# A change to a kernel

A Trainium2 kernel in raw Bass. Each change is traced through the code before it is run; then its result is given, and at the end why.

## The inputs

From the reference program:

~~~python
D_MODEL = 1024
BATCH = 1
SEQ = 512
DEPTH = 2
D_FF = 4 * D_MODEL
NORM_EPS = 1e-6
N_EVEN = (DEPTH + 1) // 2
N_ODD = DEPTH // 2
GDN_HEADS = 8
GDN_HEAD_DIM = 64
GDN_WIDTH = GDN_HEADS * GDN_HEAD_DIM
GDN_CONV = 4
GDN_CHUNK = 64
SC_WIDTH = D_MODEL - GDN_WIDTH
SC_CONV = 3
EVEN_IN = 4 * GDN_WIDTH + 2 * GDN_HEADS + 3 * SC_WIDTH
NSA_HEADS = 16
NSA_HEAD_DIM = D_MODEL // NSA_HEADS
NSA_KV_GROUPS = 4
NSA_HPG = NSA_HEADS // NSA_KV_GROUPS
NSA_KV_WIDTH = NSA_KV_GROUPS * NSA_HEAD_DIM
CMP_BLOCK = 32
CMP_STRIDE = 16
CMP_HIDDEN = 256
SEL_BLOCK = 64
N_SELECT = 16
WINDOW = 512
Q_BLOCK = 128
ODD_IN = NSA_HEADS * NSA_HEAD_DIM + 6 * NSA_KV_WIDTH + 3 * NSA_HEADS
ROPE_THETA = 500000.0
ROPE_DIM = NSA_HEAD_DIM // 4
N_HEADS = D_MODEL // 128
QK_NOPE_DIM = 64
QK_ROPE_DIM = 32
QK_HEAD_DIM = QK_NOPE_DIM + QK_ROPE_DIM
V_HEAD_DIM = 64
ATTN_WIDTH = N_HEADS * V_HEAD_DIM
Q_LORA_RANK = D_MODEL // 4
KV_LORA_RANK = D_MODEL // 4
ROPE_THETA_2 = 10000.0
N_BRANCHES = 2
def setup_inputs(seed=0):
    out = dict(first_inputs(seed))
    for name, value in second_inputs(seed + 1).items():
        if name != "x":
            out[name + "_2"] = value
    return out
def setup_inputs(seed=0):
    import zlib
    import numpy as np
    out = dict(_drawn_inputs(seed))
    spreads = {}
    factors = {'mix_norm': 4.146,
     'mlp_norm': 5.125,
     'final_norm': 5.281,
     'ev_o_norm': 8.0,
     'od_cmp_pos': 3.553,
     'norm_g_2': 4.035,
     'q_latent_g_2': 8.0,
     'kv_latent_g_2': 8.0,
     'w_uq_2': 3.502,
     'q_head_g_2': 8.0,
     'k_head_g_2': 8.0,
     'b_merge_2': 7.545}
    for name, (base, spread) in spreads.items():
        noise = np.random.default_rng([zlib.crc32(name.encode()), seed]).standard_normal(out[name].shape)
        drawn = base * np.exp(spread * noise) if base else spread * noise
        out[name] = jnp.asarray(drawn.astype(out[name].dtype))
    for name, factor in factors.items():
        out[name] = (out[name] * factor).astype(out[name].dtype)
    return out
~~~

## The kernel

This version passes the check below. Parts that the changes do not touch are left out, as marked.

~~~python
import numpy as np
from concourse import mybir
F32 = mybir.dt.float32
F32R = mybir.dt.float32r
BF16 = mybir.dt.bfloat16
ACT = mybir.ActivationFunctionType
ALU = mybir.AluOpType
AX = mybir.AxisListType.X
P = 128
T = 512
D = 1024
KT = D // P
NT = T // P
FF_PARTS = 4
RING = 3
TILES = 8
# ... lines 17 to 20 left out
N_CMP = T // 16
KC_ROW = (T + 16) // 2
MLA_H, MLA_QK, MLA_NOPE, MLA_ROPE = 8, 96, 64, 32
FG = 4
FK = T // 2 // P
ROPE_SWAP = np.roll(np.arange(MLA_ROPE), MLA_ROPE // 2)
# ... lines 27 to 32 left out
def columns(widths):
    at, out = 0, {}
# ... lines 35 to 43 left out
PARAMS, PARAMS_N = columns([
# ... lines 45 to 48 left out
def rope_rows(theta, rot, base, width):
    f4 = np.float32
    half = rot // 2
    inv = (f4(theta) ** (-np.arange(half, dtype=f4) / f4(half))).astype(f4)
    ang = np.arange(T, dtype=f4)[None, :] * inv[:, None]
    cos, sin, part = np.ones((P, T), f4), np.zeros((P, T), f4), np.zeros((P, P), f4)
# ... lines 55 to 63 left out
def constant_arrays():
# ... lines 65 to 70 left out
    phase0 = np.concatenate([
        (i // 64 == j // 64).astype(f4), (j <= i).astype(f4), np.where(i >= j, f4(0), f4(NEG)),
        pair_row.reshape(P, -1)], 1)
    cos, sin, rot = rope_rows(500000.0, NSA_D // 4, 0, NSA_D)
    t = np.arange(T).reshape(NT, P).T[:, :, None]
    c = np.arange(N_CMP)[None, None, :]
    cmp_mask = np.where((c * 16 + 31 <= t) & (c < N_CMP - 1), f4(0), f4(NEG)).reshape(P, -1)
    phase1 = np.concatenate([np.where(i <= j, f4(0), f4(NEG)), cmp_mask, rot, cos, sin], 1)
    cos, sin, _ = rope_rows(10000.0, MLA_ROPE, MLA_NOPE, P)
    half = MLA_ROPE // 2
    cos[MLA_QK:MLA_QK + half], cos[MLA_QK + half:] = -sin[MLA_NOPE:MLA_NOPE + half], sin[MLA_NOPE + half:MLA_QK]
    ang = 2 * np.pi * (np.arange(P)[:, None] * np.arange(P)[None, :] % P) / P
    norm = 1.0 / np.sqrt(T * P)
    phase2 = np.concatenate([np.cos(ang) * norm, -np.sin(ang) * norm, cos, (i // 64 == j // 64).astype(f4)], 1)
    out = [common, phase0, phase1, phase2]
    return [np.ascontiguousarray(a.astype(f4)) for a in out]
def stream_of(inp):
    blocks = []
    def pad(w, cols):
        return np.pad(w, ((0, 0), (0, cols - w.shape[1])))
    def add(tiles):
        tiles = list(tiles)
        assert len(tiles) % TILES == 0
        for n in range(0, len(tiles), TILES):
            blocks.append(np.concatenate(tiles[n:n + TILES], 1))
    def out_major(w):
# ... lines 97 to 102 stand in the diff
            add(out_major(up[:, q * D:(q + 1) * D]))
            add(out_major(down[q * D:(q + 1) * D]))
# ... lines 105 to 111 stand in the diff
        for first in (2064 + 512, 2064 + 1024, 2064):
            add(out_major(w[:, first + m * P:first + (m + 1) * P]))
    w = inp["ev_w_out"][0]
    add(out_major(w[512:]))
    add(out_major(w[:512]))
    mlp(0)
    w = inp["od_w_in"][0]
# ... lines 119 to 125 stand in the diff
    add(out_major(inp["od_w_out"][0][order]))
    mlp(1)
    ang = 2 * np.pi * (np.arange(T)[:, None] * np.arange(T)[None, :] % T) / T
    dft_even, dft_odd = np.cos(ang).astype(np.float32), np.sin(ang).astype(np.float32)
    dft_odd[0] = dft_even[T // 2]
# ... lines 131 to 139 stand in the diff
        add(out_major(np.concatenate([uq, uq[:, :, MLA_NOPE + ROPE_SWAP]], 2).reshape(256, MLA_H * P)))
        add(in_major(ukv[:, :, 1].reshape(256, 512)))
        add(out_major(za))
        add(out_major(zf))
        add(b for k in range(FK) for part in (dft_even, dft_odd) for b in in_major(part[k * P:(k + 1) * P]))
        pa, pf = out_major(inp["w_attn_proj_2"][l]), out_major(inp["w_fourier_proj_2"][l])
        for m in range(KT):
            add(out_major(ga[:, m * P:(m + 1) * P]))
            add(out_major(gf[:, m * P:(m + 1) * P]))
            add(pa[4 * m:4 * m + 4] + pf[4 * m:4 * m + 4])
        add(out_major(inp["w_out_2"][l]))
    return np.ascontiguousarray(np.stack(blocks))
def parameter_array(inp):
    out = np.zeros((P, PARAMS_N), np.float32)
    def put(name, a, n=0):
        at = PARAMS[name][0] + n
        out[:a.shape[0], at:at + a.shape[1]] = a
    def tiles(v):
        return v.reshape(-1, P).T
# ... lines 159 to 163 left out
    put("conv", inp["ev_qkv_conv"][0].reshape(4, 12, P).transpose(2, 1, 0).reshape(P, 48))
    put("sc_conv", inp["ev_sc_conv"][0].reshape(3, 4, P).transpose(2, 1, 0).reshape(P, 12))
# ... lines 166 to 187 left out
AB_ROWS = 40
# ... lines 189 to 213 left out
    if key[0] in ("kk1", "kk2", "qk"):
        return [(key[0], 2 * key[1] + s) for s in range(2)]
    if key[0] in ("y5", "d5"):
# ... lines 217 to 221 left out
def plan_core():
    block, bank, split, beside, early = {}, {}, {}, {}, set()
    uses, fills, turn, at = [0] * 8, [0] * 8, [0, 0], 0
# ... lines 225 to 227 left out
        take(key, b, key in early or pool == 1 and key[0] not in ("lat", "hs2", "kpe"))
    def take(key, b, announced=True):
# ... lines 230 to 235 left out
    def gemm(keys, blocks, pool=0, apart=False):
        nonlocal at
        if apart:
            early.update(keys[:-1])
        for key in keys:
            block[key] = (at, at + blocks - 1)
            use(key, pool)
        at += blocks
# ... lines 244 to 246 left out
        for key in keys:
# ... lines 248 to 310 left out
        for key in keys:
# ... lines 312 to 320 left out
    for l in range(LAYERS2):
# ... lines 322 to 326 left out
        for which in (1, 0):
# ... lines 328 to 349 left out
        gemm([("f", l, g) for g in range(FG)], FK)
        splits(*[("of", l, g) for g in range(FG)])
        for m in range(KT):
            each("ga", l, m, n=1)
            each("gf", l, m, n=1)
            gemm([("ya2", l, m), ("yf2", l, m)], 1, apart=True)
            splits(("m", l, m))
        each("out2", l, n=KT)
    return block, bank, split, beside, early, at
class Core:
    pass
def place(nc, c):
    at = (nc.sbuf_base + 63) // 64 * 64
    top = nc.sbuf_usable_end
    def put(name, shape, offset, dtype=F32):
        size = (4 * int(np.prod(shape[1:])) + 31) // 32 * 32
        assert offset + size <= top, (name, offset + size - top)
# ... lines 367 to 374 stand in the diff
    c.tiny, at = put("tiny", [P, 64], at)
    c.norm, at = put("norm", [P, 2, T], at)
    at_rstd = at
    c.XT, _ = put("XT", [P, 2, T], at)
    c.rstd, at = put("rstd", [P, 2, T], at)
    c.sq, at = put("sq", [P, 2, T], at)
    at = (at + 63) // 64 * 64
    phase = at
    at += 4 * PHASE_N
    at = (at + 63) // 64 * 64
# ... lines 385 to 388 left out
    h, a, local = tail, tail + 32768, at
    c.h_hi, _ = put("h_hi", [P, KT, T], h, F32R)
    c.h_lo, _ = put("h_lo", [P, KT, T], h + 16384, F32R)
# ... lines 392 to 415 left out
    c.e_row, o = put("e_row", [P, T], o)
# ... lines 417 to 421 left out
    c.S, o = put("S", [P, 4, P], h)
# ... lines 423 to 432 left out
    c.gate_row, o = put("gate_row", [P, T], o)
    c.gate, o = put("gate", [P, NT, 48], o)
# ... lines 435 to 466 left out
    c.head_t, _ = put("head_t", [P, 2, T], a + 16384)
# ... lines 468 to 476 left out
    c.kpe, _ = put("kpe", [P, T], a + 8192 + 4096)
# ... lines 478 to 481 left out
def add_semaphores(nc, ctx, c):
    def sem(name):
        return ctx.enter_context(nc.semaphore(name))
    c.raw_loaded = [sem(f"raw_loaded_{i}") for i in range(RING)]
# ... lines 486 to 495 left out
    c.w_lo_ready = sem("w_lo_ready")
    c.block_used = sem("block_used")
# ... lines 498 to 500 left out
    c.vector_step = sem("vector_step")
# ... lines 502 to 511 left out
    c.gate_ready = sem("gate_ready")
# ... lines 513 to 550 left out
def program_tensor(pe, nc, c, block, bank, split, beside, early):
    mm = nc.tensor.matmul
    ident, ones = c.common[:, 0:P], c.common[:, P:2 * P]
    sums = [0]
    def claim(key):
        b, n, _ = bank[key]
        if n:
            pe.wait_ge(c.bank_read[b], n)
        return c.psum[b]
    def claim_pair(key):
# ... lines 561 to 565 left out
        return c.pairs[b // 2]
    def fill(key):
        return c.bank_filled[bank[key][0]]
    def read(key):
        b, n, _ = bank[key]
        pe.wait_ge(c.bank_read[b], n + 1)
    def three(out, w_hi, w_lo, x_hi, x_lo, first, last):
        mm(out, w_hi, x_lo, start=first, stop=False)
        mm(out, w_lo, x_hi, start=False, stop=False)
        return mm(out, w_hi, x_hi, start=False, stop=last)
    def gemm(key, x_hi, x_lo, tile0=0, needs=None, cols=T, view=None, beside=None):
        out = claim(key)[:, 0:cols]
        if view:
            out = view(out)
        for k in range(len(x_hi)):
            b, t = block[key][0] + (tile0 + k) // TILES, (tile0 + k) % TILES
            if k == 0 or t == 0:
                pe.wait_ge(c.w_lo_ready, b + 1)
            if needs:
                needs(k)
            w = slice(t * P, t * P + P)
            ins = three(out, c.w_hi[:, b % RING, w], c.w_lo[:, b % RING, w], x_hi[k], x_lo[k],
                        k == 0, k == len(x_hi) - 1)
            if t == TILES - 1:
                ins.then_inc(c.block_used, 1)
            elif key in early and k == len(x_hi) - 1:
# ... lines 592 to 597 stand in the diff
        for k in range(n_in):
            b, half = first + k // 2, k % 2
            if half == 0:
                pe.wait_ge(c.w_lo_ready, b + 1)
            if needs:
                needs(k)
            w = slice(half * T, half * T + T)
            for tt in range(NT):
                t = slice(tt * P, tt * P + P)
                ins = three(outs[tt][:, :], x_hi[:, k, t], x_lo[:, k, t], c.w_hi[:, b % RING, w], c.w_lo[:, b % RING, w],
                            k == 0, k == n_in - 1)
            if half:
                ins.then_inc(c.block_used, 1)
            if beside:
                beside(k)
    def sum_squares(key, over, n=1, rows=P):
        out = claim(key)
        for k in range(n):
            i = sums[0]
            pe.wait_ge(c.sq_ready, i + 1)
            mm(out[0:rows, :], over, c.sq[0:rows, i % 2, :], start=k == 0, stop=k == n - 1).then_inc(c.sq_used, 1)
            sums[0] += 1
    def norm_sum(n):
        i = NORMS.index(n)
        out = claim(("ssq", n))
        pe.wait_ge(c.norm_sum, (i + 1) * (KT - 1))
        mm(out[:, :], ones, c.norm[:, i % 2, :], start=True, stop=True).then_inc(fill(("ssq", n)), 1)
    def tiles(t, n=KT, first=0):
        return [t[:, first + k, :] for k in range(n)]
    def parted(*key, first=0):
        return lambda k: pe.wait_ge(c.split_lo, split[(*key, first + k)] + 1)
    h_hi, h_lo = tiles(c.h_hi), tiles(c.h_lo)
    a_hi, a_lo = tiles(c.a_hi), tiles(c.a_lo)
    def mlp(layer):
        n = 2 * layer + 1
        for q in range(FF_PARTS):
            for m in range(KT):
                gemm(("up", layer, q, m), h_hi, h_lo, needs=parted("h", n) if q == m == 0 else None)
                if q == m == 0:
# ... lines 637 to 643 stand in the diff
    pe.wait_ge(c.phase0_loaded, 16)
    chunks = [slice(ch * P, ch * P + P) for ch in range(NT)]
    pair = [slice(64 * s, 64 * s + 64) for s in range(2)]
    low, high = pair
    AT = [(c.AT0, c.AT1)[h // 4][:, h % 4, :] for h in range(GDN_H)]
    def gates(key):
        out = claim(key)
        if key[0] == "gT":
            pe.wait_ge(c.g_ready, 1)
            for ch in range(NT):
                ins = nc.tensor.transpose(out[:, AB_ROWS * ch:AB_ROWS * ch + AB_ROWS], c.ab_row[0:AB_ROWS, chunks[ch]],
                                          ident[0:AB_ROWS, 0:AB_ROWS])
        elif key[0] == "gc":
            read(("gT",))
            ins = mm(out[:, 0:32], k0["triu"], c.tok[:, 0, :], start=True, stop=True)
        elif key[0] == "gl":
            read(("gc",))
            ins = mm(out[:, 0:32], ident[:, P - 1:P].to_broadcast([P, P]), c.tok[:, 2, :], start=True, stop=True)
# ... lines 662 to 664 left out
        elif key[0] == "gcb":
# ... lines 666 to 668 left out
            mm(out[:, :], ident[0:8, h:h + 1].to_broadcast([8, P]), c.gc_row[0:8, :], start=True, stop=False)
# ... lines 670 to 773 left out
        gemm(tile, h_hi, h_lo, beside=beside_tile(t))
# ... lines 775 to 801 left out
    for ch in range(1, NT):
# ... lines 803 to 806 left out
        out = claim(("ws", ch))
        for p in range(4):
            ins = mm(out[:, p * P:p * P + P], c.wT[:, p, t], c.S[:, p, :], start=True, stop=True)
        ins.then_inc(fill(("ws", ch)), 1)
        out = claim(("o", ch))
        for p in range(4):
            mm(out[:, p * P:p * P + P], c.S[:, p, :], c.qkv[:, p, t], start=p == 0, stop=False, skip_group_check=True)
# ... lines 814 to 818 left out
        step_out(ch)
    short_half(NT)
    sum_squares(("on", NT - 1), k0["blk64"])
    for m in range(NT + 1, KT):
        short_half(m)
    def solved(k):
        pe.wait_ge(c.split_lo, split[("ya", NT - 1)] + 1)
# ... lines 826 to 832 stand in the diff
            gemm((name, i), h_hi, h_lo)
    for kv in range(2):
        parted("kc", kv)(1)
        for m in range(2):
            rows = [[t[:, kv, :, pp:pp + 8 * (N_CMP - 1) + 1:8] for pp in range(16)] for t in (c.kc_hi, c.kc_lo)]
            gemm(("cmp1", kv, m), rows[0], rows[1], cols=5 * N_CMP,
                 view=lambda o: o.rearrange("p (g c) -> p g c", g=5))
    out = claim(("rcol",))
    pe.wait_ge(c.norm_ready, NORMS.index(2) + 1)
    for tt in range(NT):
        ins = mm(out[:, tt:tt + 1], c.norm[0:1, NORMS.index(2) % 2, tt * P:tt * P + P], ones[0:1, 0:1], start=True, stop=True)
    ins.then_inc(fill(("rcol",)), 1)
    out = claim(("gateT",))
    pe.wait_ge(c.gate_ready, 1)
    for tt in range(NT):
        ins = nc.tensor.transpose(out[:, 48 * tt:48 * tt + 48], c.gate_row[0:48, tt * P:tt * P + P], ident[0:48, 0:48])
    ins.then_inc(fill(("gateT",)), 1)
    gemm(("ks", 0), h_hi, h_lo)
    pa = {n: c.params[:, a:a + w] for n, (a, w) in PARAMS.items()}
    out = claim(("kcb",))
    read(("cmp1", 0, 0))
    read(("cmp1", 0, 1))
    for k in range(2):
        ins = mm(out[:, 0:P], pa["cmp_k_w2"][:, k * P:k * P + P], c.hid_k[:, k, :], start=k == 0, stop=k == 1)
# ... lines 857 to 874 left out
    def partners(i):
# ... lines 876 to 878 left out
        mm(out[:, :], k1["rot"], src, start=True, stop=True).then_inc(fill(("rope", i)), 1)
# ... lines 880 to 906 left out
    for i in range(len(NSA_ITEMS) + 3):
# ... lines 908 to 923 left out
        if i >= 3:
            n = i - 3
            j, qt, br = NSA_ITEMS[n]
            if qt == br == 0:
                outs[j] = claim(("o1", j))
                for s, o_rows in enumerate(halves_of):
                    r = slice(32 * ((2 * j + s) % 4), 32 * ((2 * j + s) % 4) + 32)
                    mm(outs[j][o_rows, :], c.vcb[r, 2 * (j // 4) + s, :], c.pcT[r, j // 2, :], start=True, stop=False)
            read(("t1", n))
            for kt in range(qt + 1):
                for s, o_rows in enumerate(halves_of):
                    v0 = br * 256 + (2 * (j // 4) + s) * 64
                    ins = mm(outs[j][o_rows, qt * P:qt * P + P], c.v[:, kt, v0:v0 + 64], c.probT[:, n % 4, s, kt * P:kt * P + P],
                             start=False, stop=br == 1 and kt == qt == NT - 1)
            if br == 1 and qt == NT - 1:
                ins.then_inc(c.attn_out, 1)
    for m in range(KT):
        gemm(("out", 1, m), a_hi, a_lo, needs=(lambda k: read(("o1", k))) if m == 0 else None)
    mlp(1)
    k2 = {n: c.phase2[:, a:a + w] for n, (a, w) in PHASE2.items()}
# ... lines 944 to 949 stand in the diff
                if l == 0 and name == "cq" and i == 1:
                    norm_sum(4)
                if name == "uf" and i == 1:
                    for which in (1, 0):
                        sum_squares(("lat", l, which), ones, 2)
        rope_rows_in = slice(MLA_NOPE, MLA_QK)
        out = claim(("hs2", l, "rope"))
        pe.wait_ge(c.sq_ready, sums[0] + 1)
        mm(out[:, :], ones[rope_rows_in, :], c.sq[rope_rows_in, sums[0] % 2, :], start=True, stop=True).then_inc(c.sq_used, 1)
        sums[0] += 1
        cn_hi, cn_lo = tiles(c.cn_hi, 4), tiles(c.cn_lo, 4)
        for i in range(4):
            gemm(("kn", l, i), cn_hi[2:4], cn_lo[2:4], tile0=2 * i, needs=parted("cn", l, first=2) if i == 0 else None)
        if l == 0:
            pe.wait_ge(c.phase2_loaded, 16)
        for h in range(MLA_H):
            gemm(("uq", l, h), cn_hi[0:2], cn_lo[0:2], tile0=2 * (h % 4), needs=parted("cn", l) if h == 0 else None)
# ... lines 967 to 969 left out
        for z in range(8):
            gemm((("za", "zf")[z // 4], l, z % 4), h_hi, h_lo)
            for h in {1: range(4), 3: range(4, 8)}.get(z, ()):
                sum_squares(("hs2", l, "q", h), ones[0:MLA_QK, 0:MLA_QK], rows=MLA_QK)
# ... lines 974 to 1023 left out
        for k in range(FK):
            pe.wait_ge(c.w_lo_ready, first + k + 1)
# ... lines 1026 to 1031 left out
            ins.then_inc(c.block_used, 1)
# ... lines 1033 to 1047 left out
    key = {1: ("out", 0, k), 2: ("down", 0, FF_PARTS - 1, k), 3: ("out", 1, k), "final": ("down", 1, FF_PARTS - 1, k),
           5: ("out2", 0, k)}[n]
# ... lines 1050 to 1053 left out
def program_scalar(act, nc, c, block, bank, split, early, n_blocks):
# ... lines 1055 to 1060 left out
    def weights(upto):
        while count["w"] <= min(upto, n_blocks - 1):
            b = count["w"]
            act.wait_ge(c.raw_loaded[b % RING], 16 * (b // RING + 1))
            if b >= RING:
                act.wait_ge(c.block_used, b - RING + 1)
            f(c.w_hi[:, b % RING, :], c.raw[:, b % RING, :], ACT.Copy).then_inc(c.w_hi_ready, 1)
            count["w"] += 1
    def product(key):
        weights(block[key][1] + 2)
        if key in early:
            return filled(key)
        act.wait_ge(c.block_used, block[key][1] + 1)
        return c.psum[bank[key][0]]
# ... lines 1075 to 1078 left out
    def read(key):
        b, n, _ = bank[key]
        act.wait_ge(c.bank_read[b], n + 1)
    def release(key):
        return c.bank_read[bank[key][0]]
    def step(ins):
        ins.then_inc(c.scalar_step, 1)
        count["step"] += 1
        act.wait_ge(c.scalar_step, count["step"])
# ... lines 1088 to 1092 left out
    def square(src, rows=P):
        i = count["sq"]
        f(square_buffer(i, c.sq_used, i + 1)[0:rows, :], src, ACT.Square).then_inc(c.sq_ready, 1)
        count["sq"] += 1
    def log_mean(dst, key, width, n=1, rows=P):
        count["used"] += n
        act.wait_ge(c.sq_used, count["used"])
        f(dst, c.psum[bank[key][0]][0:rows, :], ACT.Ln, bias=eps[0:rows, :], scale=1.0 / width).then_inc(release(key), 1)
    def rstds(keys, width, n=1):
        outs = [c.rstd[:, (count["rstd"] + i) % 2, :] for i in range(len(keys))]
        for key, out in zip(keys, outs):
            log_mean(out, key, width, n)
        for key, out in zip(keys, outs):
# ... lines 1106 to 1108 left out
    def hi(key, dst, after=None):
        if after:
            read(after)
        elif key in source:
            act.wait_ge(c.split_src, source[key] + 1)
        f(dst, c.stage[:, split[key] % 3, :], ACT.Copy).then_inc(c.split_hi, 1)
    def norm_tile(n, k, split_too=True):
        slot = NORMS.index(n) % 2
        x_final(act, c, bank, n, k)
        if k == 0:
            dst = c.norm[:, slot, :]
        else:
            i = count["norm_sq"]
            dst = square_buffer(i, c.norm_sum, i + 1)
            count["norm_sq"] += 1
        f(dst, c.x[:, k, :], ACT.Square).then_inc(c.norm_sq, 1)
# ... lines 1125 to 1127 left out
    def norm_root(n):
        out = c.norm[:, NORMS.index(n) % 2, :]
        f(out, filled(("ssq", n))[:, :], ACT.Ln, bias=eps, scale=1.0 / D).then_inc(release(("ssq", n)), 1)
# ... lines 1131 to 1166 left out
    ab = slice(0, AB_ROWS)
# ... lines 1168 to 1170 left out
    f(c.e_row[ab, :], c.e_row[ab, :], ACT.Ln, bias=c.common[ab, P:P + 1]).then_inc(c.g_ln_ready, 1)
# ... lines 1172 to 1183 left out
    def beside_tile(t):
        for k in range(KT):
            for key in BESIDE.get((t, k), ()):
                if key[0] == "gcb":
                    h = key[1]
                    dst, out = (c.AT0, c.AT1)[h // 4][:, h % 4, :], filled(key)
# ... lines 1190 to 1195 left out
                elif key[0] == "y5":
                    for a in range(2):
                        odd, part = slice(64 * a + 32, 64 * a + 64), (*key, a)
                        f(c.Y5[odd, :], filled(part)[odd, 0:256], ACT.Copy, scale=-1.0).then_inc(release(part), 1)
                elif key[0] == "d5":
                    part = (*key, 1)
                    f(c.XT[64:96, :, :].rearrange("p s (n e) -> p (s n) e", n=NT)[:, :, 96:128],
                      filled(part)[64:96, 0:256].rearrange("p (n e) -> p n e", n=8), ACT.Copy).then_inc(release(part), 1)
# ... lines 1204 to 1212 left out
    def inverses_back(p):
# ... lines 1214 to 1218 left out
        for b in range(4):
            dst = c.XT[32 * b:32 * b + 32, :, :].rearrange("p s (n e) -> p (s n) e", n=NT)[:, :, 32 * b:32 * b + 32]
            act.dma_start(dst, inv_t[b, :, 8 * p:8 * p + 8, :]).then_inc(c.inv_back, 16)
# ... lines 1222 to 1265 left out
        key, cols = ("ya", ch), slice(ch * P, ch * P + P)
# ... lines 1267 to 1290 left out
    f(c.gate_row[0:48, :], c.gate_row[0:48, :], ACT.Sigmoid).then_inc(c.gate_ready, 1)
# ... lines 1292 to 1304 left out
    for kv in range(2):
        for m in range(2):
# ... lines 1307 to 1309 left out
            dst, src = c.hid_k[:, m, :], out[:, 0:P]
            if kv:
                dst = c.hid_v[:, m, :].rearrange("p (g n c) -> p g n c", g=4, n=4)
                src = src.rearrange("p (g c) -> p g c", g=4).unsqueeze(2).to_broadcast([P, 4, 4, N_CMP])
            f(dst, src, ACT.Silu, bias=c.tiny[:, 8 + i:9 + i]).then_inc(release(key), 1)
    passed("ks", 0)
    key = ("kcb",)
    act.wait_ge(c.kcb_clear, 1)
    for s in range(2):
        rows = slice(64 * s, 64 * s + 64)
        src = filled(key)[rows, 0:P].rearrange("p (n s c) -> p n s c", s=2, c=N_CMP)[:, :, s]
        ins = f(c.kcb[rows, :, s, :], src, ACT.Copy)
# ... lines 1322 to 1328 left out
        key = ("pcT", qt)
# ... lines 1330 to 1345 left out
    for i in range(len(NSA_ITEMS) + 3):
        if 2 <= i < len(NSA_ITEMS) + 2:
# ... lines 1348 to 1350 left out
            f(c.probT[:, n % 4, :, 0:end], c.pairs[bank[key][0] // 2][:, :, 0:end], ACT.Copy).then_inc(release(key), 1)
# ... lines 1352 to 1367 left out
    for l in range(LAYERS2):
# ... lines 1369 to 1388 left out
        f(square_buffer(i, c.sq_used, i + 1)[rope_part, :], c.kpe[rope_part, :], ACT.Square).then_inc(c.sq_ready, 1)
# ... lines 1390 to 1397 left out
        for h in range(MLA_H):
            key = ("uq", l, h)
            f(c.q2[:, h, :], product(key)[:, :], ACT.Copy).then_inc(release(key), 1)
# ... lines 1401 to 1413 left out
        for tt in range(NT):
            key = ("v2", l, tt)
            f(c.v2[:, tt, :], product(key)[:, :], ACT.Copy).then_inc(release(key), 1)
# ... lines 1417 to 1437 left out
        for i in range(len(MLA_ITEMS) + 3):
            if 2 <= i < len(MLA_ITEMS) + 2:
                n, key = i - 2, ("t2", l, i - 2)
                filled(key)
                f(c.probT2[:, n % 2, :, :], c.pairs[bank[key][0] // 2][:, :, :], ACT.Copy).then_inc(release(key), 1)
# ... lines 1443 to 1461 left out
        for m in range(KT):
            for branch, name in enumerate(("ga", "gf")):
                key, at, gate = (name, l, m, 0), (l * 2 + branch) * KT + m, c.sig[:, 2 * (m % 2) + branch, :]
                passed(*key)
                read(key)
                f(gate, gate, ACT.Sigmoid, bias=pa["merge"][:, at:at + 1]).then_inc(c.sig_ready, 1)
# ... lines 1468 to 1476 left out
def program_vector(dve, nc, c, block, bank, split, early):
    v = nc.vector
    tt_op, stt = v.tensor_tensor, v.scalar_tensor_tensor
# ... lines 1480 to 1483 left out
    def product(key):
        if key in early:
            return filled(key)
        dve.wait_ge(c.block_used, block[key][1] + 1)
        return c.psum[bank[key][0]]
# ... lines 1489 to 1492 left out
    def read(key):
        b, n, _ = bank[key]
        dve.wait_ge(c.bank_read[b], n + 1)
    def release(key):
        return c.bank_read[bank[key][0]]
    def step(ins):
        ins.then_inc(c.vector_step, 1)
        count["step"] += 1
        dve.wait_ge(c.vector_step, count["step"])
    def rstd(rows=P):
# ... lines 1503 to 1505 left out
    def stage(key, writes=True):
# ... lines 1507 to 1509 left out
    def lo(key, hi, dst):
        dve.wait_ge(c.split_hi, split[key] + 1)
        tt_op(dst, stage(key, False), hi.bitcast(F32), ALU.subtract).then_inc(c.split_lo, 1)
    def norm_tile(n, k, gain=None):
# ... lines 1514 to 1518 left out
        if k:
# ... lines 1520 to 1522 left out
            if gain:
                lo(("h", h, k - 1), c.h_hi[:, k - 1, :], c.h_lo[:, k - 1, :])
# ... lines 1525 to 1532 left out
        return lambda k: pa[name][:, first + k:first + k + 1]
    def root(n):
        i = NORMS.index(n)
        dve.wait_ge(c.norm_ready, i + 1)
        return c.norm[:, i % 2, :]
    def sums_before_norm(n, gain, *key):
        for m in range(KT):
# ... lines 1540 to 1545 stand in the diff
    def mlp(layer, next_norm, gain):
        r = root(2 * layer + 1)
        for q in range(FF_PARTS):
            for m in range(KT + 1):
                if m < KT:
                    i, key = (layer * FF_PARTS + q) * KT + m, ("up", layer, q, m)
                    stt(c.relu[:, i % 2, :], product(key)[:, :], 0.0, r, ALU.max, ALU.mult).then_inc(release(key), 1)
# ... lines 1553 to 1559 left out
    dve.wait_ge(c.params_loaded, 16)
    gain = gains("mix_norm", 0)
    for k in range(KT + 1):
        norm_tile(0, k, gain)
    r = root(0)
    v.memset(c.XT[:, :, :], 0.0).then_inc(c.x_clear, 1)
    v.memset(c.X[:, :, :], 0.0).then_inc(c.x_clear, 1)
# ... lines 1567 to 1574 stand in the diff
        i = QKV_ORDER[n]
        key, u = ("qkv", i), c.sc[:, n % 2, :]
        y = product(key)
        tap = [pa["conv"][:, 4 * i + m:4 * i + m + 1] for m in range(4)]
        step(tt_op(u, y[:, :], r, ALU.mult))
        step(v.tensor_scalar(y[:, :], u, tap[3], None, ALU.mult))
        step(stt(y[:, 1:T], u[:, 0:T - 1], tap[2], y[:, 1:T], ALU.mult, ALU.add))
# ... lines 1582 to 1591 left out
    def beside_tile(t):
        for k in range(KT):
            for key in BESIDE.get((t, k), ()):
                if key[0] == "gT":
                    out = filled(key)[:, 0:NT * AB_ROWS].rearrange("p (n e) -> p n e", e=AB_ROWS)
# ... lines 1597 to 1606 left out
                elif key[0] == "kk1":
                    for s in range(2):
                        h = 2 * key[1] + s
                        part = ("kk1", h)
# ... lines 1611 to 1613 left out
                        for b in range(4):
                            rows = slice(32 * b, 32 * b + 32)
                            ins = tt_op(c.Ld[rows, NT * h:NT * h + NT, :], out[rows, :, rows], decay[rows, :, rows], ALU.mult)
                        ins.then_inc(release(part), 1)
                elif key[0] == "kk2":
# ... lines 1619 to 1622 left out
                    for s in range(2):
                        part = ("kk2", 2 * key[1] + s)
                        tt_op(c.MT[:, s, :], filled(part)[:, :], decay_of(part[1]), ALU.mult).then_inc(release(part), 1)
                elif key[0] == "qk":
                    for s in range(2):
                        part = ("qk", 2 * key[1] + s)
                        tt_op(decay_of(part[1]), filled(part)[:, :], decay_of(part[1]), ALU.mult).then_inc(release(part), 1)
# ... lines 1630 to 1637 left out
                elif key[0] == "d5":
                    part = (*key, 0)
                    out = filled(part)
                    v.tensor_copy(c.X[32:64, :, 0:32], tiles_of(out[32:64, 0:256], 8))
                    v.tensor_copy(c.XT[0:32, :, :].rearrange("p s (n e) -> p (s n) e", n=NT)[:, :, 32:64],
                                  tiles_of(out[0:32, 0:256], 8)).then_inc(release(part), 1)
# ... lines 1644 to 1655 left out
        key, y = ("l2", i), c.qkv[:, i, :]
# ... lines 1657 to 1666 left out
    for t, tile in enumerate(GDN_TILES):
# ... lines 1668 to 1674 left out
        elif tile[0] == "z":
            tt_op(c.z[:, tile[1], :], product(tile)[:, :], r, ALU.mult).then_inc(release(tile), 1)
        elif tile[0] == "cg":
            if tile[1]:
                lo(("yb", tile[1] - 1), c.a_hi[:, 3 + tile[1], :], c.a_lo[:, 3 + tile[1], :])
            tt_op(c.sc[:, 0, :], product(tile)[:, :], r, ALU.mult).then_inc(release(tile), 1)
# ... lines 1681 to 1694 left out
        if t == 0:
# ... lines 1696 to 1701 left out
            v.tensor_scalar(x_row, x_row, c.tiny[ab, 0:1], -1.0, ALU.mult, ALU.mult).then_inc(c.g_ready, 1)
# ... lines 1703 to 1705 left out
        if t in INVERSE_AT:
# ... lines 1707 to 1709 left out
            if INVERSE_AT[t][1] == BASE - 1:
                for half in range(2):
                    rows = slice(16 * half, 16 * half + 16)
                    v.tensor_copy(c.inv[:, rows, :], inv_rows[:, rows, :])
                    v.tensor_copy(c.invT[:, :, rows].rearrange("p m i -> p i m"), inv_rows[:, rows, :])\
                        .then_inc(release(("inv", half)), 1)
# ... lines 1716 to 1719 left out
        o, key = c.psum[bank[("o", ch)][0]], ("ya", ch)
# ... lines 1721 to 1726 left out
        key, cols = ("ya", ch), slice(ch * P, ch * P + P)
# ... lines 1728 to 1731 left out
    for ch in range(NT):
# ... lines 1733 to 1742 left out
        if ch < NT - 1:
            key = ("ds", ch)
            out = tiles_of(filled(key)[:, :], 4)
            for s, rows in enumerate(pair):
                if ch:
                    ins = tt_op(c.S[rows, :, rows], c.Sd[rows, :, :], out[rows, :, rows], ALU.add)
                else:
                    ins = v.tensor_copy(c.S[rows, :, rows], out[rows, :, rows])
# ... lines 1751 to 1760 left out
    for m in range(NT + 2, KT):
        add_to_x(("outb", m), m)
    sums_before_norm(1, gains("mlp_norm", 0), "out", 0)
    mlp(0, 2, gains("mix_norm", KT))
    v.memset(c.kc_hi[:, :, :, :].bitcast(F32), 0.0).then_inc(c.kc_pad, 1)
    v.memset(c.kc_lo[:, :, :, :].bitcast(F32), 0.0).then_inc(c.kc_pad, 1)
# ... lines 1767 to 1773 stand in the diff
            kv, i = n // 2, n % 2
            bank_key = (("kc", "vc")[kv], i)
            tt_op(stage(("kc", kv, i)), product(bank_key)[:, :], r, ALU.mult).then_inc(release(bank_key), 1)
        if n:
            kv, i = (n - 1) // 2, (n - 1) % 2
            key = ("kc", kv, i)
# ... lines 1780 to 1783 left out
            for g in range(2):
                for s in range(2):
                    rows = slice(64 * s, 64 * s + 64)
                    ins = tt_op(c.kc_lo[rows, kv, 2 * i + g, 0:T // 2], stage(key, False)[64 * g:64 * g + 64, s:T:2],
                                c.kc_hi[rows, kv, 2 * i + g, 0:T // 2].bitcast(F32), ALU.subtract)
            ins.then_inc(c.split_lo, 1)
    for i in range(8):
        stt(c.q[:, i, :], product(("q", i))[:, :], NSA_D ** -0.5, r, ALU.mult, ALU.mult).then_inc(release(("q", i)), 1)
    for kv in range(2):
        for m in range(2):
            i = 8 + 2 * kv + m
            v.tensor_copy(c.tiny[:, i:i + 1], product(("cmp1", kv, m))[:, P:P + 1]).then_inc(c.hid_bias, 1)
    v.tensor_copy(c.tiny[:, 20:24], filled(("rcol",))[:, 0:NT]).then_inc(release(("rcol",)), 1)
    v.tensor_copy(c.gate[:, :, :].rearrange("p a b -> p (a b)"), filled(("gateT",))[:, 0:NT * 48]).then_inc(release(("gateT",)), 1)
    read(("gateT",))
    def key_tile(name, i):
        dst = {"ks": c.ks, "kw": c.kw}[name]
        tt_op(dst[:, i, :], product((name, i))[:, :], r, ALU.mult).then_inc(release((name, i)), 1)
# ... lines 1802 to 1809 left out
        step(v.reduce_max(top, scores, axis=AX))
# ... lines 1811 to 1816 left out
        step(v.reduce_sum(total, e, axis=AX))
# ... lines 1818 to 1826 left out
        key, b = ("rope", i), 2 * (i % 2)
# ... lines 1828 to 1861 left out
    for i in range(len(NSA_ITEMS) + 2):
        if i < len(NSA_ITEMS):
            key, end = ("s1", i), (NSA_ITEMS[i][1] + 1) * P
            filled(key)
            v.reduce_max(c.nb[:, i % 4, 0:2], c.pairs[bank[key][0] // 2][:, :, 0:end], axis=AX, negate=True).then_inc(c.nb_ready, 1)
        if 1 <= i <= len(NSA_ITEMS):
# ... lines 1868 to 1871 left out
            for s in range(2):
                e, g = c.prob[:, n % 4, s, 0:(qt + 1) * P], NSA_H * (1 + br) + 2 * j + s
                v.tensor_scalar(e, e, c.nb[:, n % 4, 4 + s:5 + s], c.gate[:, qt, g:g + 1], ALU.mult, ALU.mult)\
# ... lines 1875 to 1887 left out
    for l in range(LAYERS2):
        r = root(4 + l)
        if l == 0:
            step(tt_op(r, r, root("final"), ALU.mult))
        for i in LATENTS:
            key = (("cq", "ckv")[i // 2], l, i % 2)
            tt_op(c.c[:, i, :], product(key)[:, :], r, ALU.mult).then_inc(release(key), 1)
        if l == 0:
# ... lines 1896 to 1903 stand in the diff
        v.memset(c.k2[swapped, :, :], 0.0).then_inc(c.k2_clear, 1)
        def group_out(g):
            key = ("uf", l, g)
            tt_op(c.u_f[:, g, :], product(key)[:, :], r, ALU.mult).then_inc(release(key), 1)
        def group_parts(g):
            u = c.u_f[:, g, :]
            read(("uf", l, g))
# ... lines 1911 to 1927 left out
        for i in range(4):
            key = ("kn", l, i)
            v.tensor_copy(c.kn[i], product(key)[:, :]).then_inc(release(key), 1)
        dve.wait_ge(c.sq_used, sq0 + 5)
        rope_sum, key = c.norm[:, 1 - NORMS.index(4 + l) % 2, :], ("hs2", l, "rope")
# ... lines 1933 to 1954 left out
        def gate_tile(z):
            key, dst = ((("za", "zf")[z // 4]), l, z % 4), (c.z_a, c.z_f)[z // 4]
            tt_op(dst[:, z % 4, :], product(key)[:, :], r, ALU.mult).then_inc(release(key), 1)
        turn_head(0)
        turn_head(1)
        for h in range(MLA_H):
            rows, i = slice(64 * (h % 2), 64 * (h % 2) + 64), h // 2
# ... lines 1962 to 1989 left out
        for i in range(len(MLA_ITEMS) + 2):
            if i < len(MLA_ITEMS):
                key = ("s2", l, i)
                filled(key)
                v.reduce_max(c.nb2[:, i % 3, 0:2], c.pairs[bank[key][0] // 2][:, :, :], axis=AX, negate=True).then_inc(c.nb2_ready, 1)
# ... lines 1995 to 2017 left out
        for g in range(FG + 1):
            if g < FG:
                key = ("f", l, g)
                tt_op(stage(("of", l, g)), product(key)[:, :], c.z_f[:, g, :], ALU.mult).then_inc(release(key), 1)
            if g:
                lo(("of", l, g - 1), c.a_hi[:, 3 + g, :], c.a_lo[:, 3 + g, :])
        for m in range(KT + 1):
            if m < KT:
                g = [c.sig[:, 2 * (m % 2) + branch, :] for branch in range(2)]
                for branch, name in enumerate(("ga", "gf")):
                    key = (name, l, m, 0)
                    tt_op(g[branch], product(key)[:, :], r, ALU.mult).then_inc(release(key), 1)
# ... lines 2030 to 2045 left out
def build(nc, in_x, in_weights, in_common, in_phase0, in_phase1, in_phase2, in_params, out):
    from contextlib import ExitStack
    block, bank, split, beside, early, n_blocks = plan_core()
    assert in_weights.shape[0] == n_blocks, (in_weights.shape, n_blocks)
    ctx = ExitStack()
    with ctx:
# ... lines 2052 to 2054 left out
        c.pairs = [ctx.enter_context(nc.psum_tensor(f"banks{2 * i}", [P, 2, T], F32)) for i in range(4)]
# ... lines 2056 to 2059 left out
        blocks = ctx.enter_context(nc.Block())
        @blocks.sync
        def _(sp):
# ... lines 2063 to 2068 left out
            with sp.Fori(1, n_blocks // RING) as turn:
                for slot in range(RING):
                    sp.wait_ge(c.w_lo_ready, (turn - 1) * RING + slot + 1)
                    sp.dma_start(c.raw[:, slot, :], in_weights[turn * RING + slot]).then_inc(c.raw_loaded[slot], 16)
            for b in range(n_blocks // RING * RING, n_blocks):
                sp.wait_ge(c.w_lo_ready, b - RING + 1)
                sp.dma_start(c.raw[:, b % RING, :], in_weights[b]).then_inc(c.raw_loaded[b % RING], 16)
# ... lines 2076 to 2081 left out
        def _(pool):
# ... lines 2083 to 2085 left out
            with pool.Fori(0, n_blocks // RING) as turn:
                for slot in range(RING):
                    pool.wait_ge(c.w_hi_ready, turn * RING + slot + 1)
                    low_part(slot).then_inc(c.w_lo_ready, 1)
            for b in range(n_blocks // RING * RING, n_blocks):
                pool.wait_ge(c.w_hi_ready, b + 1)
                low_part(b % RING).then_inc(c.w_lo_ready, 1)
# ... lines 2093 to 2116 left out
~~~

## The check

Each version is built for the chip and then run in the instruction-level simulator with its race detector on. The run must end, and the outputs must be finite and agree with the reference within bounds. A version can fail by a data race, a semaphore race, a deadlock, NaN or inf, wrong values, a read of memory that it has not written, or a refusal by the build. The simulator fills memory that was never written with NaN and refuses most reads of bytes that still belong to an earlier tile.

## Change 1, to the kernel above

~~~diff
--- before.py
+++ after.py
@@ -97,6 +97,9 @@
         return [w[k:k + P, m:m + P] for m in range(0, w.shape[1], P) for k in range(0, w.shape[0], P)]
     def in_major(w):
         return [w[k:k + P, m:m + P] for k in range(0, w.shape[0], P) for m in range(0, w.shape[1], P)]
+    def narrow(w):
+        part = pad(w, 64).reshape(KT, P, 64).transpose(1, 2, 0).reshape(P, 64 * KT)
+        blocks.append(np.concatenate([part, part], 1))
     def mlp(layer):
         up, down = inp["w_up"][layer], inp["w_down"][layer]
         for q in range(FF_PARTS):
@@ -105,7 +108,7 @@
     w = inp["ev_w_in"][0]
     ab = np.zeros((D, P), w.dtype)
     ab[:, 0:GDN_H], ab[:, 32:32 + GDN_H] = w[:, 2048:2056], w[:, 2056:2064]
-    add(out_major(ab))
+    narrow(ab[:, 0:64])
     for first in (512, 0, 1024, 1536):
         add(out_major(w[:, first:first + 512]))
     for m in range(4):
@@ -119,7 +122,7 @@
     order = [d for h in NSA_HEADS for d in range(h * NSA_D, (h + 1) * NSA_D)]
     gate = [3 * h + branch for branch in range(3) for h in NSA_HEADS]
     kc, vc, ks, vs, kw, vw = [w[:, 1024 + 256 * n:1280 + 256 * n] for n in range(6)]
-    add(out_major(pad(w[:, 2560:2608][:, gate], P)))
+    narrow(w[:, 2560:2608][:, gate])
     for part in (kc, vc, w[:, order], inp["od_cmp_k_w1"][0], inp["od_cmp_v_w1"][0], ks, kw):
         add(out_major(part))
     add(in_major(np.concatenate([vs, vw], 1)))
@@ -131,9 +134,10 @@
     for l in range(LAYERS2):
         w = inp["w_in_2"][l]
         cq, ckv, kpe, za, uf, zf, ga, gf = np.split(w, np.cumsum([256, 256, 32, 512, 512, 512, 1024]), axis=1)
-        kpe = np.concatenate([np.zeros((D, MLA_NOPE), w.dtype), kpe, kpe[:, ROPE_SWAP]], 1)
-        for part in (ckv, cq, kpe, uf):
-            add(out_major(part))
+        add(out_major(ckv))
+        add(out_major(cq))
+        narrow(np.concatenate([kpe, kpe[:, ROPE_SWAP]], 1))
+        add(out_major(uf))
         ukv = inp["w_ukv_2"][l].reshape(256, MLA_H, 2, 64)
         add(out_major(ukv[:, :, 0].reshape(256, 512)))
         uq = inp["w_uq_2"][l].reshape(256, MLA_H, MLA_QK)
@@ -367,8 +371,8 @@
         return nc.alloc_sbuf_tensor_at(name, shape, dtype, offset=offset), offset + size
     c.x, at = put("x", [P, KT, T], at)
     c.raw, at = put("raw", [P, RING, TILES * P], at)
-    c.w_hi, at = put("w_hi", [P, RING, TILES * P], at, F32R)
-    c.w_lo, at = put("w_lo", [P, RING, TILES * P], at, F32R)
+    c.w, at = put("w", [P, RING, 2, TILES * P], at, F32R)
+    c.w_hi, c.w_lo = c.w[:, :, 0], c.w[:, :, 1]
     c.stage, at = put("stage", [P, 3, T], at)
     c.common, at = put("common", [P, COMMON_N], at)
     c.params, at = put("params", [P, PARAMS_N], at)
@@ -592,6 +596,18 @@
                 ins.then_inc(fill(key), 1)
             if beside:
                 beside(k)
+    def narrow(key, needs=None):
+        out, b = claim(key), block[key][0]
+        pe.wait_ge(c.w_lo_ready, b + 1)
+        half = TILES * P // 2
+        pairs = c.w[:, b % RING].rearrange("p a e -> p (a e)")[:, half:3 * half]
+        for k in range(KT):
+            if needs:
+                needs(k)
+            w = pairs[:, k:k + (P - 1) * KT + 1:KT]
+            mm(out, w, h_lo[k], start=k == 0, stop=False)
+            ins = mm(out, w, h_hi[k], start=False, stop=k == KT - 1)
+        ins.then_inc(c.block_used, 1)
     def token_major(keys, x_hi, x_lo, n_in, needs=None, beside=None):
         outs = [claim(key) for key in keys]
         first, last = block[keys[0]]
@@ -637,7 +653,7 @@
                     norm_sum(n)
             for m in range(KT):
                 gemm(("down", layer, q, m), a_hi, a_lo, needs=parted("a", layer, q) if m == 0 else None)
-    gemm(("ab",), h_hi, h_lo, needs=parted("h", 0))
+    narrow(("ab",), needs=parted("h", 0))
     pe.wait_ge(c.common_loaded, 16)
     norm_sum(0)
     k0 = {n: c.phase0[:, a:a + w] for n, (a, w) in PHASE0.items()}
@@ -826,7 +842,7 @@
     for m in range(KT):
         gemm(("out", 0, m), a_hi[0:4], a_lo[0:4], tile0=4 * (m % 2), needs=solved if m == 0 else None)
     mlp(0)
-    gemm(("gl_gates",), h_hi, h_lo, needs=parted("h", 2))
+    narrow(("gl_gates",), needs=parted("h", 2))
     norm_sum(2)
     for name, n in (("kc", 2), ("vc", 2), ("q", 8)):
         for i in range(n):
@@ -944,6 +960,9 @@
     for l in range(LAYERS2):
         for name, n in (("ckv", 2), ("cq", 2), ("kpe", 1), ("uf", 4)):
             for i in range(n):
+                if name == "kpe":
+                    narrow((name, l, i))
+                    continue
                 gemm((name, l, i), h_hi, h_lo, needs=parted("h", 4 + l) if name == "ckv" and i == 0 else None)
                 if name == "ckv" and i == 0:
                     norm_sum(5 if l else "final")
@@ -1540,6 +1559,12 @@
             add_to_x((*key, m), m)
             norm_tile(n, m, gain)
         norm_tile(n, KT, gain)
+    def both_parts(dst, spare, key, rows, others, r):
+        out = product(key)
+        tt_op(spare, out[others, :], r[others, :], ALU.mult)
+        step(tt_op(dst, out[rows, :], r[rows, :], ALU.mult))
+        tt_op(dst, dst, spare, ALU.add).then_inc(release(key), 1)
+        read(key)
     def add_to_x(key, m):
         out = product(key)
         tt_op(c.x[:, m, :], c.x[:, m, :], out[:, :], ALU.add).then_inc(release(key), 1)
@@ -1567,8 +1592,7 @@
     ab = slice(0, AB_ROWS)
     x_row, e_row = c.ab_row[ab, :], c.e_row[ab, :]
     key = ("ab",)
-    tt_op(x_row, product(key)[ab, :], r[ab, :], ALU.mult).then_inc(release(key), 1)
-    read(key)
+    both_parts(x_row, e_row, key, slice(0, AB_ROWS), slice(64, 64 + AB_ROWS), r)
     step(v.tensor_scalar(x_row, x_row, pa["ab_sign"][ab, :], pa["dt_bias"][ab, :], ALU.mult, ALU.add))
     stt(e_row, x_row, -1.0, x_row, ALU.mult, ALU.max).then_inc(c.g_e_ready, 1)
     def causal_taps(n):
@@ -1767,7 +1791,7 @@
     v.memset(c.kcb[:, :, :, :], 0.0).then_inc(c.kcb_clear, 1)
     r = root(2)
     key = ("gl_gates",)
-    tt_op(c.gate_row[0:48, :], product(key)[0:48, :], r[0:48, :], ALU.mult).then_inc(release(key), 1)
+    both_parts(c.gate_row[0:48, :], c.gate_row[64:112, :], key, slice(0, 48), slice(64, 112), r)
     dve.wait_ge(c.kc_pad, 2)
     for n in range(5):
         if n < 4:
@@ -1896,8 +1920,7 @@
             dve.wait_ge(c.phase2_loaded, 16)
         pe_rows, swapped, key, k_gain = slice(MLA_NOPE, MLA_QK), slice(MLA_QK, P), ("kpe", l, 0), pa["k_head"][:, l:l + 1]
         sq0 = squares_before(l)
-        tt_op(c.kpe[MLA_NOPE:P, :], product(key)[MLA_NOPE:P, :], r[MLA_NOPE:P, :], ALU.mult).then_inc(release(key), 1)
-        read(key)
+        both_parts(c.kpe[MLA_NOPE:P, :], c.head_t[MLA_NOPE:P, 0, :], key, slice(MLA_NOPE, P), slice(0, MLA_NOPE), r)
         t0, t1 = c.head_t[pe_rows, 0, :], c.head_t[pe_rows, 1, :]
         stt(t0, c.kpe[pe_rows, :], k_gain[pe_rows, :], k2["cos_sin"][pe_rows, :], ALU.mult, ALU.mult).then_inc(c.kpe_ready, 1)
         stt(t1, c.kpe[swapped, :], k_gain[swapped, :], k2["cos_sin"][swapped, :], ALU.mult, ALU.mult)
~~~

### Trace

1. The hunks, in order.
- `stream_of`: adds `narrow(w)`, which appends one block of shape P x 1024 made of `[part, part]`.
- `narrow` replaces `add(out_major(...))` for ab, the gates and kpe. kpe drops its 64 zero columns.
- `place`: one `c.w` of [P, RING, 2, 1024] in F32R, with `c.w_hi` and `c.w_lo` as views.
- Tensor program: a new `narrow(key)` replaces `gemm` for `("ab",)`, `("gl_gates",)` and `("kpe", l, 0)`.
- Vector program: a new `both_parts` adds two row ranges of the bank. Its spare buffers are `e_row`, `gate_row[64:112]` and `head_t[64:128, 0]`.

2. Stream layout. `pad(w, 64).reshape(KT, P, 64).transpose(1, 2, 0)` gives [P, 64, 8], so column m*8+k holds w[k*128+p, m]. `part` has 512 columns and the doubled block has 1024 = TILES*P, which stacks with the others. The old form had eight 128x128 tiles for one output tile, also one block. The block count that `build` asserts against the planner is therefore unchanged. ab has 64 columns, the gates 48 padded to 64, and kpe 32+32 = 64.

3. `c.w` space and views. The old pair took 2 * 4 * 3 * 1024 = 24576 bytes; the new tensor takes 4 * 3 * 2 * 1024 = 24576. Later offsets stay where they were. `c.w_hi[:, b % RING, w]` indexes a view of shape [P, RING, 1024]. The body of `low_part` is left out; the view has the shape the old tensor had.

4. Which columns does `narrow` multiply? `c.w[:, b % RING]` flattens contiguously to hi|hi|lo|lo, each 512 wide. `[512:1536]` is hi|lo.
- k=0 takes 0:1017:8, which is 128 columns. Entries 0..63 are hi of w[:, m], and 64..127 are lo.
- k=3 takes 3:1020:8.
- k=7 takes 7:1024:8, whose last index is 1023.

All are in bounds. Out rows 0..63 collect w_hi.T x and rows 64..127 collect w_lo.T x, with x = h_lo then h_hi. Their sum is the old three products plus lo*lo, so precision does not drop.

5. Is the operand legal? The stationary operand is F32R with a step of 8 elements, along the free dimension only, and 128 columns. The moving operand is [P, 512]. The output is 512 fp32, one bank. `start` is set on the first of 16 products only, and nothing else starts a group in that claimed bank in between. `out` is passed without a slice; since the pairs are [P, 2, T], a single bank must be a view of one, though its defining line is left out.

6. Tensor waits. `pe.wait_ge(c.w_lo_ready, b + 1)` covers lo of block b, and the pool makes lo only after `w_hi_ready` reaches b+1, so hi is covered too. `needs(k)` runs before each k with `parted("h", n)`; split_lo also follows split_hi. `block_used` rises once, on the last matmul, as `gemm` did at t == 7. Matmuls complete in program order, so slot reuse at b+3 stays guarded.

7. `both_parts` on ab. `product(key)` waits for block_used. Op one writes e_row[0:40] from PSUM rows 64..103 times r[64:104]. Op two writes ab_row[0:40] and is followed by the `step` wait. Op three adds them and increments bank_read; `read(key)` then waits for it. Is the spare complete at op three? Only op two carries the increment. The Trainium skill describes VectorE's queue as strict FIFO, and a held or drained op starts only when the previous one has emptied the pipe; op two's completion therefore comes after op one's. The loop over `c.kc_lo` relies on the same property when it increments on its last op only. The following `stt(e_row, ...)` runs after `read(key)`, so the spare has been consumed.

8. Is r valid at rows 64 and up? `norm_sum` multiplies by full `ones` into `out[:, :]`, and the root covers all partitions. The added rows hold the same value per token, so scaling both parts before the add is right.

9. Gates: rows 0:48 and spare `gate_row[64:112]`. `tt_op(dst, dst, spare, ALU.add)` takes two SBUF inputs that start at partitions 0 and 64, in different quadrants. The Trainium skill says the back end compares these starts for `tensor_tensor` and can refuse them, and that such an op can hang together with a later unwaited one. First, the hang: `read(key)` directly follows and waits on that op's own increment, so no later instruction is exposed. Second, the refusal: the printed `tt_op(c.kc_lo[rows, ...], stage(key, False)[64 * g:64 * g + 64, s:T:2], c.kc_hi[rows, ...]...)` with g=0, s=1 already has SBUF inputs at 0 and 64, and that version builds under this check. This check's build thus accepts the form. The risk is left small but not nil.

10. Who else uses gate_row[64:112]? The tensor is [P, T] and the next put starts after it; Sigmoid and the transposes use 0:48 only. Bytes there from the earlier phase have the same owners as rows 0:48, and product waits for PE work after the MLP. ACT's sigmoid must follow the release; its wait is left out, but the release now sits on the final add.

11. kpe: PSUM rows 64:128 go to `c.kpe[64:128]`, and rows 0:64 go to `head_t[64:128, 0]`. Both SBUF inputs of the add start at 64. Rows 64..95 hold kpe and 96..127 the swapped copy, as the old zero padding arranged. head_t overlays the a_lo area, whose last PE reads precede the kpe block; `product` orders that. For l=1, t0 was already written into the same slot at this point, with only kpe's own wait between; rows 96..127 are new, and turn_head's lines are left out. `kpe_ready` still follows the `read(key)` wait.

12. `step` raises count["step"] together with its semaphore, so later thresholds shift consistently. Each key's bank_read still rises once.

13. Weighing: the layout, counts and waits close. The riskiest new access is the add of gate_row[0:48] and [64:112]. It is closed against a hang by `read(key)`, and against refusal by the kc_lo subtraction with the same starts. The forecast is a pass.

Verdict before the run: it passes the check (chance of passing: 80 in 100).

### Result

The version passed the check. It also gave the right result on a Trainium2 chip.

## Why change 1 passed

A near version failed with a data race:

~~~text
RaceCondition: Single-core race (core 0)
READ(gate_row_102) without proper synchronization with prior op WRITE(gate_row_102) which is DVE instruction #486, but this READ is only synchronized with DVE instructions through #485.
Prior Instruction I-4045 : DVE TensorTensor wait:S[bank_read_1]>=28 out=[dt.float32@gate_row_102_set:[[512, 48], [1, 512]]] in=[dt.float32@gate_row_102_set:[[512, 48], [1, 512]], dt.float32@gate_row_102_set+32768:[[512, 48], [1, 512]]] op=AluOpType.add  update:S[vector_step]++1
[cut]
~~~

From that version to this one:

~~~diff
--- before.py
+++ after.py
@@ -1562,8 +1562,8 @@
     def both_parts(dst, spare, key, rows, others, r):
         out = product(key)
-        step(tt_op(spare, out[others, :], r[others, :], ALU.mult))
-        tt_op(dst, out[rows, :], r[rows, :], ALU.mult).then_inc(release(key), 1)
+        tt_op(spare, out[others, :], r[others, :], ALU.mult)
+        step(tt_op(dst, out[rows, :], r[rows, :], ALU.mult))
+        tt_op(dst, dst, spare, ALU.add).then_inc(release(key), 1)
         read(key)
-        step(tt_op(dst, dst, spare, ALU.add))
     def add_to_x(key, m):
         out = product(key)
~~~

The easiest place to break is the hand-over of `gate_row` to another engine. `both_parts` writes `dst` twice: the product with `r`, then the sum with `spare`. Only the second value is finished.

The passing version puts the announcement on the last write: `tt_op(dst, dst, spare, ALU.add).then_inc(release(key), 1)`. A reader that waits on that bank's `bank_read` therefore follows the sum.

The near version put `then_inc(release(key), 1)` on the multiply, and the add raised only `vector_step`. Its message names the add on `gate_row` as the unsynchronised write, DVE #486, which updates `S[vector_step]`. The READ was ordered only through #485, likely the multiply that carried the release. The message does not print the reader; it is likely ScalarE's `f(c.gate_row[0:48, :], c.gate_row[0:48, :], ACT.Sigmoid)`, whose wait is left out.

The rule comes from the code and the message: the increment that a reader waits on must not come before the last write; on the last write, as here, it covers it.

Moving the release cost the add its `read(key)` wait. `step(...)` on the multiply replaces it for `dst`. The spare's write carries no increment, but the `step(...)` wait on the multiply, which comes after it on the same engine, covers it too. The Trainium skill measured that a semaphore or one intervening VectorE op each removes a stale same-engine read.

The trace in hindsight. The forecast was right. Step 10 decided it: "the release now sits on the final add". It rested on a left-out ScalarE wait, said so, and did not develop what an earlier release would do; the near run shows that.

Step 6 overstates one point: `needs(k)` runs with `parted("h", n)` for ab and the gates only, while kpe's `narrow((name, l, i))` passes no `needs` and relies on the waits of the first `ckv` product before it. Recounted: `c.w` takes 24576 bytes as the old pair did, and k=7 ends at 7 + 127*8 = 1023.

Step 7 argued the spare from queue order and pipe drain. The Trainium skill warns that the drain alone does not make a same-engine read safe; the `step` wait on the multiply is the firmer ground.

The result settles step 9's refusal doubt: inputs at partitions 0 and 64 were built, and the chip run gave the right result. Step 5's bank view and step 11's placement of `head_t` over `a_lo` rested on left-out lines.

To carry over. When one write of a buffer becomes a product followed by an in-place add, check that the semaphore another engine waits on does not rise before the add, and that the add still waits for the product.
